# A change to a kernel

A Trainium2 kernel in Tile for eight cores. Each change is traced through the code before it is run; then its result is given, and at the end why.

## The inputs

From the reference program:

~~~python
D_MODEL = 1024
BATCH = 1
SEQ = 2048
DEPTH = 2
N_META = 16
BLOCK = 128
META_PAD = BLOCK - N_META
HEAD_DIM = 64
ROPE_THETA = 10000.0
NORM_EPS = 1e-6
NEG_INF = -1e30
SWA_HEADS = D_MODEL // (2 * HEAD_DIM)
SWA_KV_HEADS = SWA_HEADS // 4
SWA_GROUP = SWA_HEADS // SWA_KV_HEADS
SWA_WINDOW = 128
SWA_WIDTH = SWA_HEADS * HEAD_DIM
SWA_KV_WIDTH = SWA_KV_HEADS * HEAD_DIM
CONV_CHANNELS = D_MODEL // 2
CONV_WIDTH = 31
CONV_LN_EPS = 1e-5
SB_HEADS = D_MODEL // HEAD_DIM
SB_WIDTH = SB_HEADS * HEAD_DIM
AB_SPLITS = (SWA_WIDTH, SWA_KV_WIDTH, SWA_KV_WIDTH, SWA_WIDTH, 2 * CONV_CHANNELS, CONV_CHANNELS)
AB_IN = sum(AB_SPLITS)
AB_MIX = SWA_WIDTH + CONV_CHANNELS
SB_SPLITS = (SB_WIDTH, SB_WIDTH, SB_WIDTH, SB_WIDTH)
SB_IN = sum(SB_SPLITS)
N_EVEN = (DEPTH + 1) // 2
N_ODD = DEPTH // 2
kernel_name = "hybrid_swa_conformer_stickbreaking_trunk"
_drawn_inputs = setup_float32
def setup_float32(seed: int = 0) -> dict:
    key = jax.random.key(0)
    ks = jax.random.split(key, 16)
    f32 = jnp.float32
    nrm = lambda k, s: jax.random.normal(k, s, dtype=f32)
    return {
        "x": nrm(ks[0], (BATCH, SEQ, D_MODEL)),
        "meta_tokens": nrm(ks[1], (N_META, D_MODEL)),
        "ab_pre_norm": 1.0 + 0.05 * nrm(ks[2], (N_EVEN, D_MODEL)),
        "ab_w_in": nrm(ks[3], (N_EVEN, D_MODEL, AB_IN)) * D_MODEL ** -0.5,
        "ab_sinks": nrm(ks[4], (N_EVEN, SWA_HEADS)),
        "ab_conv_w": nrm(ks[5], (N_EVEN, CONV_WIDTH, CONV_CHANNELS)) * CONV_WIDTH ** -0.5,
        "ab_conv_b": 0.02 * nrm(ks[6], (N_EVEN, CONV_CHANNELS)),
        "ab_conv_ln_g": 1.0 + 0.05 * nrm(ks[7], (N_EVEN, CONV_CHANNELS)),
        "ab_conv_ln_b": 0.02 * nrm(ks[8], (N_EVEN, CONV_CHANNELS)),
        "ab_w_pw2": nrm(ks[9], (N_EVEN, CONV_CHANNELS, CONV_CHANNELS)) * CONV_CHANNELS ** -0.5,
        "ab_w_out": nrm(ks[10], (N_EVEN, AB_MIX, D_MODEL)) * AB_MIX ** -0.5,
        "ab_post_norm": 1.0 + 0.05 * nrm(ks[11], (N_EVEN, D_MODEL)),
        "sb_pre_norm": 1.0 + 0.05 * nrm(ks[12], (N_ODD, D_MODEL)),
        "sb_w_in": nrm(ks[13], (N_ODD, D_MODEL, SB_IN)) * D_MODEL ** -0.5,
        "sb_w_out": nrm(ks[14], (N_ODD, SB_WIDTH, D_MODEL)) * SB_WIDTH ** -0.5,
        "sb_post_norm": 1.0 + 0.05 * nrm(ks[15], (N_ODD, D_MODEL)),
    }
def setup_float32(seed=0):
    import zlib
    import numpy as np
    out = dict(_drawn_inputs(seed))
    spreads = {}
    factors = {'ab_sinks': 8.0, 'ab_conv_ln_b': 3.337}
    for name, (base, spread) in spreads.items():
        noise = np.random.default_rng([zlib.crc32(name.encode()), seed]).standard_normal(out[name].shape)
        drawn = base * np.exp(spread * noise) if base else spread * noise
        out[name] = __import__('jax').numpy.asarray(drawn.astype(out[name].dtype))
    for name, factor in factors.items():
        out[name] = (out[name] * factor).astype(out[name].dtype)
    return out
def setup_inputs():
    return {k: jnp.asarray(v).astype(jnp.bfloat16) for k, v in setup_float32(0).items()}
~~~

## The kernel

This version passes the check below.

~~~python
from contextlib import ExitStack
import numpy as np
import ml_dtypes
import concourse.bass as bass
import concourse.tile as tile
from concourse import mybir
from concourse.kernels.custom_comms.mesh import tile_mesh_allgather_device
from concourse.libnrt import PhysicalAddress
from concourse.replica_groups import get_dma_mask_from_physical, logical_to_physical_core_id
F32 = mybir.dt.float32
BF = mybir.dt.bfloat16
I32 = mybir.dt.int32
ACT = mybir.ActivationFunctionType
ALU = mybir.AluOpType
AX = mybir.AxisListType
GROUPS = [list(range(8))]
NEG = -1e30
LEFT = 2.0 ** -36
def input_shard_spec():
    return {}
def _consts():
    bf = ml_dtypes.bfloat16
    half = 32
    inv = 10000.0 ** (-np.arange(half, dtype=np.float64) / half)
    rope = np.zeros((8, 128, 2, 400), np.float32)
    for r in range(8):
        pos = np.concatenate([16 + 256 * r - 128 + np.arange(384), np.arange(16)]).astype(np.float64)
        ang = inv[:, None] * pos[None, :]
        rope[r, :, 0] = np.tile(np.cos(ang), (4, 1))
        rope[r, :, 1] = np.tile(np.sin(ang), (4, 1))
    rot = np.zeros((128, 128), np.float32)
    for h in range(2):
        for i in range(32):
            rot[64 * h + i, 64 * h + 32 + i] = -1.0
            rot[64 * h + 32 + i, 64 * h + i] = 1.0
    qi = np.arange(128)[:, None]
    kj = np.arange(128)[None, :]
    m0 = np.zeros((8, 128, 2, 272), np.float32)
    m0[:, :, :, 16:144] = np.where(kj > qi, 0.0, NEG)[None, :, None]
    m0[:, :, :, 144:272] = np.where(kj <= qi, 0.0, NEG)[None, :, None]
    m0[0, :, 0, 16:144] = NEG
    mm = np.where(np.arange(16)[None, :] <= np.arange(16)[:, None], 0.0, NEG).astype(np.float32)
    pad = np.zeros((8, 128, 256), np.float32)
    for row in (0, 64):
        pad[0, row, 0:112] = -1e9
        pad[0, row, 128:240] = -1e9
    flag = np.zeros((8, 128, 2), np.float32)
    flag[1:, :, 0] = 1.0
    flag[0, :, 1] = 1.0
    cmask = np.zeros((128, 32), np.float32)
    cmask[np.arange(128), np.arange(128) % 32] = 0.5
    packa = np.zeros((128, 304), np.float32)
    packa[:, 0:128] = np.eye(128)
    packa[:, 128:256] = rot.T
    packa[:, 256:288] = cmask
    packa[0:16, 288:304] = mm
    packb = np.concatenate([rope.reshape(8, 128, 800), m0.reshape(8, 128, 544), flag, pad[:, :, 0:128]], axis=2)
    fbias = np.zeros((8, 17, 128, 2), np.float32)
    for r in range(8):
        for t in range(16):
            fbias[r, t, :, 0] = 0.0 if t <= 2 * r - 2 else 1e9
            fbias[r, t, :, 1] = 0.0 if t <= 2 * r - 1 else 1e9
        fbias[r, 16, :, 0] = 0.0 if r else 1e9
    return dict(fbias=fbias.reshape(136, 128, 2), packa=packa.astype(bf), packb=packb.astype(bf))
def _peer(arm, rank):
    phys = logical_to_physical_core_id(arm.logical - arm.logical % 8 + rank)
    return PhysicalAddress.from_phys(phys), get_dma_mask_from_physical(arm.pa.phys, phys)
def _engines_from(arm, rank):
    phys = logical_to_physical_core_id(arm.logical - arm.logical % 8 + rank)
    return bin(get_dma_mask_from_physical(phys, arm.pa.phys)).count("1")
def kernel(tc, ins, outs):
    nc = tc.nc
    out = outs[0]
    C = _consts()
    cd = {k: nc.inline_tensor(v, name="k_" + k) for k, v in C.items()}
    pid = nc.partition_id()
    x = ins["x"]
    POOL, SP = mybir.EngineType.Pool, mybir.EngineType.SP
    gath_in = nc.dram_tensor("gath_in", [2, 128, 1024], BF)
    gath = nc.dram_tensor("gath", [9, 2, 128, 1024], BF)
    cwdram = nc.dram_tensor("cwdram", [4, 8, 512], BF)
    ubd = [nc.dram_tensor("ubd%d" % j, [256, 336], BF) for j in range(2)]
    import contextlib
    with contextlib.ExitStack() as st:
        cpool = st.enter_context(tc.sbuf_pool(name="const", bufs=1))
        keep = st.enter_context(tc.sbuf_pool(name="keep", bufs=1))
        psA = st.enter_context(tc.psum_pool(name="psA", bufs=2))
        psB = st.enter_context(tc.psum_pool(name="psB", bufs=1))
        psT = st.enter_context(tc.psum_pool(name="psT", bufs=1))
        l0 = contextlib.ExitStack()
        xp = l0.enter_context(tc.sbuf_pool(name="xp", bufs=1))
        xin = xp.tile([128, 3, 1024], BF, name="xin")
        xm = xp.tile([16, 1024], BF, name="xm")
        hstart = (pid * 256 + 1920) % 2048
        nc.sync.dma_start(out=xin[:, 1, :], in_=x[0, bass.ds(pid * 256, 128), :])
        nc.sync.dma_start(out=xin[:, 2, :], in_=x[0, bass.ds(pid * 256 + 128, 128), :])
        nc.sync.dma_start(out=xin[:, 0, :], in_=x[0, bass.ds(hstart, 128), :])
        packa = cpool.tile([128, 304], BF, name="packa")
        nc.scalar.dma_start(out=packa[:], in_=cd["packa"][:, :])
        ident, rotT, cmask, mm = packa[:, 0:128], packa[:, 128:256], packa[:, 256:288], packa[0:16, 288:304]
        vecs = cpool.tile([28, 128], BF, name="vecs")
        vl = [("ab_pre_norm", 8), ("ab_conv_b", 4), ("ab_conv_ln_g", 4), ("ab_conv_ln_b", 4), ("sb_pre_norm", 8)]
        vo = [0, 8, 12, 16, 20]
        nc.scalar.dma_start(out=vecs[0:8, :], in_=ins["ab_pre_norm"][0, :].rearrange("(c p) -> c p", p=128))
        nc.scalar.dma_start(out=xm[:], in_=ins["meta_tokens"][:, :])
        sink = cpool.tile([128, 8], BF, name="sink")
        nc.scalar.dma_start(out=sink[:], in_=ins["ab_sinks"][0, :].partition_broadcast(128))
        w_in_d = ins["ab_w_in"][0].rearrange("(c p) n -> p c n", p=128)
        w0 = l0.enter_context(tc.sbuf_pool(name="w0", bufs=1))
        lw = contextlib.ExitStack()
        win = lw.enter_context(tc.sbuf_pool(name="win", bufs=1, side="right"))
        wq = win.tile([128, 8, 768], BF, name="wq")
        wglu = win.tile([128, 8, 1024], BF, name="wglu")
        wga = win.tile([128, 8, 512], BF, name="wga")
        wgb = win.tile([128, 8, 512], BF, name="wgb")
        packb = cpool.tile([128, 1474], BF, name="packb")
        nc.sync.dma_start(out=packb[:], in_=cd["packb"][bass.ds(pid, 1)].rearrange("o p a -> (o p) a"))
        rope = packb[:, 0:800].rearrange("p (a t) -> p a t", a=2)
        m0 = packb[:, 800:1344].rearrange("p (a t) -> p a t", a=2)
        pad = packb[:, 1346:1474]
        nc.sync.dma_start(out=wq[:], in_=w_in_d[:, :, 0:768])
        nc.sync.dma_start(out=wglu[:], in_=w_in_d[:, :, 1280:2304])
        cwr = cpool.tile([128, 4, 32], BF, name="cwr")
        nc.sync.dma_start(out=wga[:], in_=w_in_d[:, :, 768:1280])
        nc.sync.dma_start(out=wgb[:], in_=w_in_d[:, :, 2304:2816])
        wpw = w0.tile([128, 4, 512], BF, name="wpw")
        wo0 = w0.tile([128, 8, 1024], BF, name="wo0")
        gpost = cpool.tile([128, 2, 1024], BF, name="gpost")
        w1d = ins["sb_w_in"][0].rearrange("(c p) n -> p c n", p=128)
        mhalf = cpool.tile([128, 4], F32, name="mhalf")
        nc.gpsimd.memset(mhalf[:], -0.5)
        onesb = cpool.tile([128, 128], BF, name="onesb")
        nc.vector.memset(onesb[:], 1.0)
        onesf = cpool.tile([128, 128], F32, name="onesf")
        identf = cpool.tile([128, 128], F32, name="identf")
        flag = cpool.tile([128, 2], F32, name="flag")
        kT1 = keep.tile([128, 3, 8, 128], BF, name="kT1")
        v1 = keep.tile([128, 3, 1024], BF, name="v1")
        mtu = keep.tile([128, 8, 16], BF, name="mtu")
        mt = keep.tile([128, 8, 128], BF, name="mt")
        vec = cpool.tile([128, 28], F32, name="vec")
        GAB, CB, LG, LB, GSB = 0, 8, 12, 16, 20
        def rstd_of(dst, ss, n, p=128):
            t = keep.tile([128, 4], F32, name="rs_tmp", tag="rs_tmp", bufs=4)
            nc.vector.tensor_scalar(t[:p, :n], ss, 1.0 / 1024, 1e-6, ALU.mult, ALU.add)
            nc.gpsimd.tensor_tensor(dst, t[:p, :n], mhalf[:p, :n], ALU.pow)
        a0 = l0.enter_context(tc.sbuf_pool(name="a0", bufs=1))
        hnT = a0.tile([128, 8, 400], BF, name="hnT")
        sq = a0.tile([128, 1024], BF, name="sq")
        ss0 = a0.tile([128, 4], F32, name="ss0")
        rs0 = a0.tile([128, 4], F32, name="rs0")
        nc.vector.memset(ss0[:], 1.0)
        def proj(ps, w, col, t0, t1, rhs=hnT):
            for c in range(8):
                nc.tensor.matmul(ps, w(c, col), rhs[:, c, t0:t1], start=(c == 0), stop=(c == 7))
        def w_lin(t):
            return lambda c, col: t[:, c, col:col + 128]
        qT = a0.tile([128, 4, 272], BF, name="qT")
        kT = a0.tile([128, 2, 400], BF, name="kT")
        def rope_out(dst, ps, t0, t1, n):
            qb = a0.tile([128, 400], BF, name="qb", tag="qb", bufs=2)
            nc.scalar.copy(qb[:, :n], ps)
            ps2 = psB.tile([128, 512], F32, name="ps2", tag="b")
            nc.tensor.matmul(ps2[:, :n], rotT, qb[:, :n], start=True, stop=True)
            t1_ = a0.tile([128, 400], BF, name="r1", tag="r1", bufs=2)
            t2_ = a0.tile([128, 400], BF, name="r2", tag="r2", bufs=2)
            nc.vector.tensor_tensor(t1_[:, :n], qb[:, :n], rope[:, 0, t0:t1], ALU.mult)
            nc.vector.tensor_tensor(t2_[:, :n], ps2[:, :n], rope[:, 1, t0:t1], ALU.mult)
            nc.vector.tensor_tensor(dst, t1_[:, :n], t2_[:, :n], ALU.add)
        ub = a0.tile([128, 4, 336], BF, name="ub")
        nc.vector.memset(ub[:, :, 286:316], 0.0)
        nc.vector.memset(ub[:, :, 332:336], 0.0)
        xs4 = a0.tile([128, 16, 330], BF, name="xs4")
        def f_q(i):
            ps = psA.tile([128, 512], F32, name="psq", tag="a")
            proj(ps[:, :272], w_lin(wq), 128 * i, 128, 400)
            rope_out(qT[:, i, :], ps[:, :272], 128, 400, 272)
        v0 = a0.tile([128, 4, 128], BF, name="v0")
        wkd = a0.tile([128, 8, 2, 2, 64], BF, name="wkd")
        xt = [(xin[:, 1, :], 128, 128), (xin[:, 2, :], 128, 256), (xm[:], 16, 384), (xin[:, 0, :], 128, 0)]
        ET = mybir.EngineType
        with tc.manual_schedule(engines={ET.PE, ET.DVE, ET.Pool, ET.Activation, ET.SP}):
            vps = psT.tile([128, 152], BF, name="vps", tag="t")
            nc.tensor.transpose(vps[:, 0:8], vecs[0:8, :], ident[0:8, 0:8])
            nc.vector.tensor_copy(vec[:, 0:8], vps[:, 0:8])
            for i, (t, p, c0) in enumerate(xt):
                nc.scalar.activation(sq[:p, :], t, ACT.Square, accum_out=ss0[:p, i:i + 1])
                rstd_of(rs0[:p, i:i + 1], ss0[:p, i:i + 1], 1, p)
            def x_out(i, tp):
                t, p, c0 = xt[i]
                nc.vector.tensor_tensor(hnT[:, 0:5, c0:c0 + p], tp[:, 0:5, :p], vec[:, GAB:GAB + 5].unsqueeze(2).to_broadcast([128, 5, p]), ALU.mult)
                for c in range(5, 8):
                    nc.scalar.activation(hnT[:, c, c0:c0 + p], tp[:, c, :p], ACT.Copy, scale=vec[:, GAB + c:GAB + c + 1])
            prev = None
            for i, (t, p, c0) in enumerate(xt):
                xn = a0.tile([128, 1024], BF, name="xn", tag="xn", bufs=2)
                nc.vector.tensor_scalar(xn[:p, :], t, rs0[:p, i:i + 1], None, ALU.mult)
                tp = psA.tile([128, 8, 128], BF, name="tp", tag="a")
                for c in range(8):
                    nc.tensor.transpose(tp[:, c, :p], xn[:p, 128 * c:128 * c + 128], ident[:p, :p])
                if prev:
                    x_out(i - 1, prev)
                prev = tp
            x_out(3, prev)
            nc.gpsimd.tensor_copy(wkd[:, :, :, 0, :], wq[:, :, 512:640].rearrange("p c (k d) -> p c k d", k=2))
            nc.vector.tensor_copy(wkd[:, :, :, 1, :], wq[:, :, 512:640].rearrange("p c (k d) -> p c k d", k=2))
            f_q(0)
            for k in range(2):
                ps = psA.tile([128, 512], F32, name="psk", tag="a")
                proj(ps[:, :400], lambda c, kk: wkd[:, c, kk].rearrange("p a d -> p (a d)"), k, 0, 400)
                rope_out(kT[:, k, :], ps[:, :400], 0, 400, 400)
            ps = psA.tile([128, 512], F32, name="psv", tag="a")
            for t in range(4):
                p = 128 if t < 3 else 16
                for c in range(8):
                    nc.tensor.matmul(ps[:p, 128 * t:128 * t + 128], hnT[:, c, 128 * t:128 * t + p], wq[:, c, 640:768], start=(c == 0), stop=(c == 7))
            nc.scalar.copy(v0[:, 0:3, :], ps[:, 0:384].rearrange("p (t d) -> p t d", t=3))
            nc.scalar.copy(v0[:16, 3, :], ps[:16, 384:512])
            for o, (k, n) in list(zip(vo, vl))[1:]:
                nc.scalar.dma_start(out=vecs[o:o + n, :], in_=ins[k][0, :].rearrange("(c p) -> c p", p=128))
            nc.scalar.dma_start(out=cwdram[:, 0:7, :], in_=ins["ab_conv_w"][0, 0:28].rearrange("(q s) c -> s q c", s=4))
            nc.scalar.dma_start(out=cwdram[0:3, 7, :], in_=ins["ab_conv_w"][0, 28:31])
            nc.scalar.dma_start(out=cwdram[3:4, 7, :], in_=ins["ab_conv_w"][0, 30:31])
            nc.sync.dma_start(out=wpw[:], in_=ins["ab_w_pw2"][0].rearrange("(c p) n -> p c n", p=128))
            nc.sync.dma_start(out=cwr[:], in_=cwdram[:, :, :].rearrange("s q (g c) -> (q g) s c", c=32))
            nc.sync.dma_start(out=wo0[:], in_=ins["ab_w_out"][0].rearrange("(c p) n -> p c n", p=128))
            for j, k in enumerate(("ab_post_norm", "sb_post_norm")):
                nc.sync.dma_start(out=gpost[:, j, :], in_=ins[k][0, :].partition_broadcast(128))
            nc.gpsimd.memset(onesf[:], 1.0)
            nc.gpsimd.memset(kT1[:, 0], 0.0)
            nc.gpsimd.memset(v1[:, 0], 0.0)
            nc.gpsimd.memset(mt[:], 0.0)
            nc.gpsimd.tensor_copy(identf[:], ident)
            nc.gpsimd.tensor_copy(flag[:], packb[:, 1344:1346])
        def f_vec():
            vps = psT.tile([128, 152], BF, name="vps", tag="t")
            nc.tensor.transpose(vps[:, 0:28], vecs[:], ident[0:28, 0:28])
            nc.vector.tensor_copy(vec[:, 8:28], vps[:, 8:28])
        def f_glu(i):
            psb = psA.tile([128, 512], F32, name="psgb", tag="a")
            proj(psb[:, :302], w_lin(wglu), 512 + 128 * i, 98, 400)
            tb = a0.tile([128, 302], BF, name="tb", tag="tb", bufs=2)
            nc.scalar.activation(tb[:], psb[:, :302], ACT.Tanh, scale=0.5)
            psa = psA.tile([128, 512], F32, name="psga", tag="a")
            proj(psa[:, :302], w_lin(wglu), 128 * i, 98, 400)
            nc.vector.scalar_tensor_tensor(ub[:, i, 0:286], tb[:, 0:286], 1.0, psa[:, 0:286], ALU.add, ALU.mult)
            nc.vector.scalar_tensor_tensor(ub[:, i, 316:332], tb[:, 286:302], 1.0, psa[:, 286:302], ALU.add, ALU.mult)
            if i % 2 == 1:
                j = i - 1
                nc.vector.tensor_scalar(ub[:, j:j + 2, 0:30], ub[:, j:j + 2, 0:30], flag[:, 0:1], None, ALU.mult)
                nc.vector.scalar_tensor_tensor(ub[:, j:j + 2, 14:30], ub[:, j:j + 2, 316:332], flag[:, 1:2], ub[:, j:j + 2, 14:30], ALU.mult, ALU.add)
                ud = ubd[j // 2]
                nc.sync.dma_start(out=ud[:, :].rearrange("(i p) t -> p i t", p=128), in_=ub[:, j:j + 2, :])
                for s in range(4):
                    nc.sync.dma_start(out=xs4[32 * s:32 * s + 32, 4 * j:4 * j + 8, :], in_=ud[:, s:s + 330].rearrange("(g c) t -> c g t", c=32))
        ga = a0.tile([128, 4, 272], BF, name="ga")
        gb = a0.tile([128, 4, 272], BF, name="gb")
        def f_gate(w, g, i):
            ps = psA.tile([128, 512], F32, name="psg", tag="a")
            proj(ps[:, :272], w_lin(w), 128 * i, 128, 400)
            tg = a0.tile([128, 272], BF, name="tg", tag="tg", bufs=2)
            nc.scalar.activation(tg[:], ps[:, :272], ACT.Tanh, scale=0.5)
            nc.vector.scalar_tensor_tensor(g[:, i, :], tg[:], 1.0, ps[:, :272], ALU.add, ALU.mult)
        mixT = a0.tile([128, 8, 272], BF, name="mixT")
        nsink = cpool.tile([128, 8], F32, name="nsink")
        nc.vector.tensor_scalar(nsink[:], sink[:], -1.0, None, ALU.mult)
        state = {}
        def at_a(i, qb):
            kv = i // 2
            np_ = 128 if qb < 2 else 16
            nk = 272 if qb < 2 else 16
            q0 = 128 * qb
            sc = psB.tile([128, 2, 512], F32, name="sc", tag="b2", bufs=2)
            for h in range(2):
                r = slice(64 * h, 64 * h + 64)
                nc.tensor.matmul(sc[:np_, h, 0:16], qT[r, i, q0:q0 + np_], kT[r, kv, 384:400], start=True, stop=(qb < 2), skip_group_check=True)
                if qb < 2:
                    nc.tensor.matmul(sc[:, h, 16:272], qT[r, i, q0:q0 + 128], kT[r, kv, q0:q0 + 256], start=True, stop=False, skip_group_check=True)
            for h in range(2):
                if qb < 2:
                    nc.tensor.matmul(sc[:, h, 16:272], ident, m0[:, qb, 16:272], start=False, stop=True, skip_group_check=True)
                else:
                    nc.tensor.matmul(sc[:16, h, 0:16], ident[0:16, 0:16], mm, start=False, stop=True, skip_group_check=True)
            nm = a0.tile([128, 2], F32, name="nm", tag="nm", bufs=3)
            nc.vector.tensor_reduce(nm[:np_], sc[:np_, :, 0:nk], AX.X, ALU.max, negate=True)
            m_ = a0.tile([128, 2], F32, name="m_", tag="m_", bufs=3)
            ns = nsink[:np_, 2 * i:2 * i + 2]
            nc.vector.scalar_tensor_tensor(m_[:np_], nm[:np_], 0.125, ns, ALU.mult, ALU.min)
            p_ = a0.tile([128, 2, 272], BF, name="p_", tag="p_", bufs=3)
            rsum = a0.tile([128, 4], F32, name="rsum", tag="rsum", bufs=3)
            dsk = a0.tile([128, 2], F32, name="dsk", tag="dsk", bufs=3)
            nc.vector.tensor_tensor(dsk[:np_], m_[:np_], ns, ALU.subtract)
            for h in range(2):
                nc.scalar.activation(p_[:np_, h, 0:nk], sc[:np_, h, 0:nk], ACT.Exp, bias=m_[:np_, h:h + 1], scale=0.125, accum_out=rsum[:np_, h:h + 1])
            nc.scalar.activation(rsum[:np_, 2:4], dsk[:np_], ACT.Exp)
            nc.vector.tensor_tensor(dsk[:np_], rsum[:np_, 0:2], rsum[:np_, 2:4], ALU.add)
            rd = a0.tile([128, 2], F32, name="rd", tag="rd", bufs=3)
            nc.vector.reciprocal(rd[:np_], dsk[:np_])
            for h in range(2):
                nc.vector.tensor_scalar(p_[:np_, h, 0:nk], p_[:np_, h, 0:nk], rd[:np_, h:h + 1], None, ALU.mult)
            state[i, qb] = p_
        def at_b(i, qb):
            p_ = state[i, qb]
            np_ = 128 if qb < 2 else 16
            tp = psT.tile([128, 2, 3, 128], BF, name="tpp", tag="t")
            pT = a0.tile([128, 2, 3, 128], BF, name="pT", tag="pT", bufs=2)
            for h in range(2):
                nc.tensor.transpose(tp[:16, h, 0, :np_], p_[:np_, h, 0:16], ident[:np_, :np_])
                if qb < 2:
                    nc.tensor.transpose(tp[:, h, 1, :], p_[:, h, 16:144], ident)
                    nc.tensor.transpose(tp[:, h, 2, :], p_[:, h, 144:272], ident)
            nc.scalar.copy(pT[:16, :, 0, :np_], tp[:16, :, 0, :np_])
            if qb < 2:
                nc.vector.tensor_copy(pT[:, :, 1:3, :], tp[:, :, 1:3, :])
            state[i, qb] = pT
        def at_c(i, qb):
            pT = state.pop((i, qb))
            vr = slice(64 * (i // 2), 64 * (i // 2) + 64)
            np_ = 128 if qb < 2 else 16
            q0 = 128 * qb
            o = psB.tile([128, 512], F32, name="o0", tag="b")
            for h in range(2):
                r = slice(64 * h, 64 * h + 64)
                nc.tensor.matmul(o[r, 0:np_], v0[0:16, 3, vr], pT[:16, h, 0, :np_], start=True, stop=(qb == 2))
                if qb < 2:
                    nc.tensor.matmul(o[r, 0:128], v0[:, qb, vr], pT[:, h, 1, :], start=False, stop=False)
                    nc.tensor.matmul(o[r, 0:128], v0[:, qb + 1, vr], pT[:, h, 2, :], start=False, stop=True)
            nc.vector.scalar_tensor_tensor(mixT[:, i, q0:q0 + np_], o[:, 0:np_], 0.5, ga[:, i, q0:q0 + np_], ALU.mult, ALU.mult)
        yb = a0.tile([128, 4, 272], BF, name="yb")
        cws = a0.tile([128, 8, 16], F32, name="cws")
        cwd = a0.tile([128, 16, 8, 32], BF, name="cwd")
        def f_cw():
            tpw = psT.tile([128, 128], BF, name="tpw", tag="t")
            nc.tensor.transpose(tpw[:], cwr[:].rearrange("p s c -> p (s c)"), ident)
            nc.scalar.copy(cws[:].rearrange("p q g -> p (q g)"), tpw[:])
            nc.gpsimd.memset(cws[96:128, 7, :], 0.0)
        def f_cwd(i):
            nc.gpsimd.tensor_tensor(
                cwd[:, 4 * i:4 * i + 4],
                cmask.unsqueeze(1).unsqueeze(1).to_broadcast([128, 4, 8, 32]),
                cws[:].rearrange("p q g -> p g q")[:, 4 * i:4 * i + 4].unsqueeze(3).to_broadcast([128, 4, 8, 32]), ALU.mult)
        def f_conv(i):
            ps = psA.tile([128, 512], F32, name="psc", tag="a")
            for q in range(8):
                for g in range(4):
                    nc.tensor.matmul(ps[32 * g:32 * g + 32, :302], cwd[:, 4 * i + g, q, :], xs4[:, 4 * i + g, 4 * q:4 * q + 302], start=(q == 0), stop=(q == 7), skip_group_check=True, tile_position=(0, 32 * g))
            nc.scalar.activation(yb[:, i, 0:256], ps[:, 0:256], ACT.Identity, bias=vec[:, CB + i:CB + i + 1])
            nc.scalar.activation(yb[:, i, 256:272], ps[:, 286:302], ACT.Identity, bias=vec[:, CB + i:CB + i + 1])
        mean = a0.tile([128, 272], BF, name="mean")
        xc = a0.tile([128, 4, 272], BF, name="xc")
        sqc = a0.tile([128, 4, 272], BF, name="sqc")
        c2 = a0.tile([128, 4, 272], BF, name="c2")
        def f_ln1():
            mps = psA.tile([128, 512], F32, name="mps", tag="a")
            for i in range(4):
                nc.tensor.matmul(mps[:, :272], onesb[:], yb[:, i, :], start=(i == 0), stop=(i == 3))
            nc.scalar.activation(mean[:], mps[:, :272], ACT.Copy, scale=1.0 / 512)
            nc.vector.tensor_tensor(xc[:], yb[:], mean[:].unsqueeze(1).to_broadcast([128, 4, 272]), ALU.subtract)
            nc.vector.tensor_tensor(sqc[:], xc[:], xc[:], ALU.mult)
        def f_ln2():
            vps2 = psB.tile([128, 512], F32, name="vps2", tag="b")
            for t in range(3):
                p = 128 if t < 2 else 16
                for i in range(4):
                    nc.tensor.matmul(vps2[:p, t:t + 1], sqc[:, i, 128 * t:128 * t + p], onesb[:, 0:1], start=(i == 0), stop=(i == 3))
            var = a0.tile([128, 4], F32, name="var")
            nc.gpsimd.memset(var[:], 1.0)
            nc.vector.tensor_scalar(var[:, 0:2], vps2[:, 0:2], 1.0 / 512, 1e-5, ALU.mult, ALU.add)
            nc.vector.tensor_scalar(var[:16, 2:3], vps2[:16, 2:3], 1.0 / 512, 1e-5, ALU.mult, ALU.add)
            rv = a0.tile([128, 4], F32, name="rv")
            nc.gpsimd.tensor_tensor(rv[:, 0:3], var[:, 0:3], mhalf[:, 0:3], ALU.pow)
            rb = psA.tile([128, 512], F32, name="rb", tag="a")
            for t in range(3):
                p = 128 if t < 2 else 16
                dg = a0.tile([128, 128], F32, name="dg", tag="dg", bufs=2)
                nc.vector.tensor_scalar(dg[:p, :p], identf[:p, :p], rv[:p, t:t + 1], None, ALU.mult)
                nc.tensor.matmul(rb[:, 128 * t:128 * t + p], onesf[:p, :], dg[:p, :p], start=True, stop=True)
            state["rb"] = rb
        def f_ln3():
            rb = state["rb"]
            nc.vector.tensor_tensor(xc[:], xc[:], rb[:, 0:272].unsqueeze(1).to_broadcast([128, 4, 272]), ALU.mult)
            for i in range(4):
                nc.vector.tensor_scalar(xc[:, i, :], xc[:, i, :], vec[:, LG + i:LG + i + 1], vec[:, LB + i:LB + i + 1], ALU.mult, ALU.add)
            for i in range(2):
                nc.scalar.activation(sqc[:, 2 * i:2 * i + 2], xc[:, 2 * i:2 * i + 2], ACT.Tanh, scale=0.5)
                nc.vector.scalar_tensor_tensor(c2[:, 2 * i:2 * i + 2], sqc[:, 2 * i:2 * i + 2], 1.0, xc[:, 2 * i:2 * i + 2], ALU.add, ALU.mult)
        def f_ln4():
            for j in range(4):
                ps = psA.tile([128, 512], F32, name="psp", tag="a")
                for i in range(4):
                    nc.tensor.matmul(ps[:, :272], wpw[:, i, 128 * j:128 * j + 128], c2[:, i, :], start=(i == 0), stop=(i == 3))
                nc.vector.scalar_tensor_tensor(mixT[:, 4 + j, :], ps[:, :272], 0.25, gb[:, j, :], ALU.mult, ALU.mult)
        ys = {}
        def wout0(t, cs):
            p = 128 if t < 2 else 16
            if t not in ys:
                ys[t] = psB.tile([128, 2, 512], F32, name="y", tag="b2", bufs=2)
            for n in range(2):
                for c in cs:
                    nc.tensor.matmul(ys[t][:p, n, :], mixT[:, c, 128 * t:128 * t + p], wo0[:, c, 512 * n:512 * n + 512], start=(c == 0), stop=(c == 7), skip_group_check=True)
        units = [(i, qb) for i in range(4) for qb in (0, 1, 2)]
        F = lambda f, *a: (lambda: f(*a))
        plan = {
            0: [F(f_glu, 0), F(f_q, 1)], 1: [F(f_glu, 1), F(f_gate, wga, ga, 0)], 2: [F(f_glu, 2), F(f_q, 2)], 3: [F(f_glu, 3)],
            4: [F(f_gate, wga, ga, 1), F(f_q, 3)], 5: [F(f_conv, 0)], 6: [F(f_conv, 1), F(f_gate, wga, ga, 2)], 7: [F(f_conv, 2)], 8: [F(f_conv, 3), F(f_gate, wga, ga, 3)],
            9: [F(f_ln1), F(f_gate, wgb, gb, 0)], 10: [F(f_gate, wgb, gb, 1)], 11: [F(f_ln2), F(f_gate, wgb, gb, 2)],
            12: [F(f_ln3), F(f_gate, wgb, gb, 3)],
        }
        with tc.manual_schedule(engines={mybir.EngineType.PE}):
            for n in range(len(units) + 3):
                todo = plan.get(n, [])
                if n < len(units):
                    at_a(*units[n])
                if n == 2:
                    f_vec()
                    f_cw()
                    for i in range(4):
                        f_cwd(i)
                for f in todo[0:1]:
                    f()
                if 2 <= n <= len(units) + 1:
                    at_b(*units[n - 2])
                for f in todo[1:]:
                    f()
                if n >= 3:
                    at_c(*units[n - 3])
        lw.close()
        wl1 = st.enter_context(tc.sbuf_pool(name="wl1", bufs=1, side="right", reuse_waits="tile"))
        w1 = [wl1.tile([128, 8, 1024], BF, name="w1_%d" % j) for j in range(3)]
        for j in (1, 0, 2):
            nc.sync.dma_start(out=w1[j][:], in_=w1d[:, :, 1024 * j:1024 * (j + 1)])
        wout0(1, range(4))
        f_ln4()
        wout0(0, range(4))
        h1 = keep.tile([128, 2, 1024], F32, name="h1")
        h1nT = keep.tile([128, 8, 256], BF, name="h1nT")
        st1 = keep.tile([128, 16], F32, name="st1")
        hds = {}
        def n_a(t):
            p = 128 if t < 2 else 16
            y = ys[t][:p].rearrange("p a b -> p (a b)")
            sqt = a0.tile([128, 1024], BF, name="sqt", tag="sqt", bufs=2)
            nc.scalar.activation(sqt[:p], y, ACT.Square, accum_out=st1[:p, 4 * t:4 * t + 1])
            rstd_of(st1[:p, 4 * t + 1:4 * t + 2], st1[:p, 4 * t:4 * t + 1], 1, p)
        def n_b(t):
            p = 128 if t < 2 else 16
            y = ys[t][:p].rearrange("p a b -> p (a b)")
            yg = a0.tile([128, 1024], F32, name="yg", tag="yg", bufs=2)
            if t == 2:
                hds[2] = a0.tile([16, 1024], F32, name="hm")
            hd, xs = (h1[:, t, :], xin[:, 1 + t, :]) if t < 2 else (hds[2][:], xm[:])
            hds[t] = hd
            sqt = a0.tile([128, 1024], BF, name="sqt", tag="sqt", bufs=2)
            s2 = a0.tile([128, 2], F32, name="s2", tag="s2", bufs=2)
            for n in range(2):
                cs = slice(512 * n, 512 * n + 512)
                nc.vector.scalar_tensor_tensor(yg[:p, cs], y[:, cs], st1[:p, 4 * t + 1:4 * t + 2], gpost[:p, 0, cs], ALU.mult, ALU.mult)
                nc.vector.tensor_tensor(hd[:, cs], yg[:p, cs], xs[:, cs], ALU.add)
                nc.scalar.activation(sqt[:p, cs], hd[:, cs], ACT.Square, accum_out=s2[:p, n:n + 1])
            nc.vector.tensor_tensor(st1[:p, 4 * t + 2:4 * t + 3], s2[:p, 0:1], s2[:p, 1:2], ALU.add)
            rstd_of(st1[:p, 4 * t + 3:4 * t + 4], st1[:p, 4 * t + 2:4 * t + 3], 1, p)
        def n_c(t):
            p = 128 if t < 2 else 16
            hn = a0.tile([128, 1024], BF, name="hn", tag="hn", bufs=2)
            rs = st1[:p, 4 * t + 3:4 * t + 4]
            nc.scalar.activation(hn[:p, 0:512], hds[t][:, 0:512], ACT.Copy, scale=rs)
            nc.vector.tensor_scalar(hn[:p, 512:1024], hds[t][:, 512:1024], rs, None, ALU.mult)
            tp = psT.tile([128, 8, 128], BF, name="tp1", tag="t")
            for c in range(8):
                nc.tensor.transpose(tp[:, c, :p], hn[:p, 128 * c:128 * c + 128], ident[:p, :p])
            k = 3 if t < 2 else 0
            dst = h1nT[:, :, 128 * t:128 * t + 128] if t < 2 else mtu[:]
            nc.vector.tensor_tensor(dst[:, k:8], tp[:, k:8, :p], vec[:, GSB + k:GSB + 8].unsqueeze(2).to_broadcast([128, 8 - k, p]), ALU.mult)
            for c in range(k):
                nc.scalar.activation(dst[:, c], tp[:, c, :], ACT.Copy, scale=vec[:, GSB + c:GSB + c + 1])
        wout0(1, range(4, 8))
        n_a(1)
        wout0(0, range(4, 8))
        n_a(0)
        n_b(1)
        n_b(0)
        n_c(1)
        n_c(0)
        wout0(2, range(8))
        n_a(2)
        n_b(2)
        n_c(2)
        nc.vector.tensor_scalar(mt[:, :, 112:128], mtu[:], flag[:, 1:2], None, ALU.mult)
        l0.close()
        wl3 = st.enter_context(tc.sbuf_pool(name="wl3", bufs=1))
        wg1 = wl3.tile([128, 8, 1024], BF, name="wg1")
        nc.sync.dma_start(out=wg1[:], in_=w1d[:, :, 3072:4096])
        wo1 = wl3.tile([128, 8, 1024], BF, name="wo1")
        nc.sync.dma_start(out=wo1[:], in_=ins["sb_w_out"][0].rearrange("(c p) n -> p c n", p=128))
        a1 = st.enter_context(tc.sbuf_pool(name="a1", bufs=1))
        qT1 = a1.tile([128, 8, 256], BF, name="qT1")
        gT1 = a1.tile([128, 8, 256], BF, name="gT1")
        one_c = a1.tile([128, 4, 257], BF, name="one_c")
        nc.gpsimd.memset(one_c[:], 0.0)
        nc.gpsimd.memset(one_c[:, :, 256:257], 1.0)
        wts = []
        for b in range(3):
            wt = a1.tile([128, 4, 257], F32, name="wt%d" % b)
            nc.gpsimd.memset(wt[:, :, 256:257], 0.0)
            wts.append(wt)
        def kown(i, t):
            ps = psA.tile([128, 512], F32, name="psk1", tag="a")
            proj(ps[:, :128], w_lin(w1[1]), 128 * i, 128 * t, 128 * t + 128, h1nT)
            nc.scalar.copy(kT1[:, 1 + t, i, :], ps[:, :128])
        def qown(i):
            ps = psA.tile([128, 512], F32, name="psq1", tag="a")
            proj(ps[:, :256], w_lin(w1[0]), 128 * i, 0, 256, h1nT)
            nc.scalar.copy(qT1[:, i, :], ps[:, :256])
        def vown(t, ns=(0, 1)):
            for n in ns:
                ps = psA.tile([128, 512], F32, name="psv1", tag="a")
                for c in range(8):
                    nc.tensor.matmul(ps[:], h1nT[:, c, 128 * t:128 * t + 128], w1[2][:, c, 512 * n:512 * n + 512], start=(c == 0), stop=(c == 7))
                nc.scalar.copy(v1[:, 1 + t, 512 * n:512 * n + 512], ps[:])
        def gproj(i):
            ps = psA.tile([128, 512], F32, name="psg1", tag="a")
            proj(ps[:, :256], w_lin(wg1), 128 * i, 0, 256, h1nT)
            sg = a1.tile([128, 256], BF, name="sg", tag="sg", bufs=2)
            nc.scalar.activation(sg[:], ps[:, :256], ACT.Sigmoid)
            gx = a1.tile([128, 256], F32, name="gx", tag="gx", bufs=2)
            nc.scalar.copy(gx[:], ps[:, :256])
            nc.gpsimd.tensor_tensor(gT1[:, i, :], sg[:], gx[:], ALU.mult)
        def kmeta():
            ps = psA.tile([128, 512], F32, name="pskm", tag="a")
            for i in range(8):
                proj(ps[:, 16 * i:16 * i + 16], w_lin(w1[1]), 128 * i, 112, 128, mt)
            kx = kT1[:, 0, :, 112:128]
            nc.vector.tensor_tensor(kx, kx, ps[:, 0:128].rearrange("p (i t) -> p i t", i=8), ALU.add)
        def vmeta():
            ps = psA.tile([128, 512], F32, name="psvm", tag="a")
            for i in range(8):
                proj(ps[:, 16 * i:16 * i + 16], w_lin(w1[2]), 128 * i, 112, 128, mt)
            nc.scalar.copy(vt[:, :, 112:128], ps[:, 0:128].rearrange("p (i t) -> p i t", i=8))
            tp = psT.tile([128, 8, 128], BF, name="tpv", tag="t")
            for i in range(8):
                nc.tensor.transpose(tp[:, i, :], vt[:, i, :], ident)
            nc.vector.tensor_tensor(v1[:, 0], v1[:, 0], tp[:].rearrange("p i t -> p (i t)"), ALU.add)
        pl = a1.tile([128, 2, 16], F32, name="pl")
        avs = {}
        cnt = [0]
        dummy = a1.tile([1, 1], F32, name="dummy")
        fl = a1.tile([128, 4], F32, name="fl")
        fli = a1.tile([1, 2], I32, name="fli")
        def older_flag():
            nc.vector.tensor_reduce(fl[:, 0:2], pl[:], AX.X, ALU.max)
            nc.vector.scalar_tensor_tensor(fl[:, 2:3], fl[:, 0:1], flag[:, 0:1], fl[:, 1:2], ALU.mult, ALU.max)
            nc.vector.tensor_scalar(fl[:, 3:4], fl[:, 2:3], LEFT, None, ALU.is_gt)
            fp = psT.tile([1, 1], F32, name="fp", tag="t")
            nc.tensor.matmul(fp[:], onesf[:, 0:1], fl[:, 3:4], start=True, stop=True)
            nc.vector.tensor_copy(fli[:, 0:1], fp[:])
        def older_keys(qb, some):
            qs = slice(128 * qb, 128 * qb + 128)
            D = lambda a, n: bass.ds(a, n)
            def keys(K, V, nk, bias):
                n1 = nk + 1
                with tc.For_i(0, 4, 1) as g:
                    z = psB.tile([128, 4, 256], F32, name="zf", tag="b2", bufs=2)
                    qk = a1.tile([128, 2, 2, 128], BF, name="qk", tag="qk")
                    nc.vector.tensor_copy(qk[:, 0], qT1[:, D(2 * g, 2), qs])
                    nc.vector.tensor_copy(qk[:, 1, :, :nk], K[:, D(2 * g, 2), :])
                    for hh in range(4):
                        r = slice(64 * (hh // 2), 64 * (hh // 2) + 64)
                        nc.tensor.matmul(z[:, hh, :nk], qk[r, 0, hh % 2, :], qk[r, 1, hh % 2, :nk], start=True, stop=True, skip_group_check=True)
                    w = a1.tile([128, 4 * 257], F32, name="wf", tag="P", bufs=2)[:, 0:4 * n1]
                    P = a1.tile([128, 4 * 257], F32, name="Pf", tag="P", bufs=2)[:, 0:4 * n1]
                    d = a1.tile([128, 1024], F32, name="df", tag="yg1", bufs=1)[:, 0:4 * n1]
                    w4, P4, d4 = (t.rearrange("p (a t) -> p a t", a=4) for t in (w, P, d))
                    nc.vector.memset(w, 0.0)
                    nc.scalar.activation(w4[:, :, 0:nk], z[:, :, 0:nk], ACT.Sigmoid, scale=-0.125, bias=bias)
                    nc.vector.memset(d, 0.0)
                    left = pl[:, qb, D(4 * g, 4)]
                    nc.vector.tensor_copy(d4[:, :, nk], left)
                    nc.vector.tensor_tensor_scan(P[:, ::-1], w[:, ::-1], d[:, ::-1], 1.0, ALU.mult, ALU.add)
                    nc.vector.tensor_copy(left, P4[:, :, 0])
                    a_ = a1.tile([128, 4, 128], BF, name="af", tag="af", bufs=1)
                    nc.vector.tensor_tensor(a_[:, :, 0:nk], P4[:, :, 1:n1], P4[:, :, 0:nk], ALU.subtract)
                    tp = psT.tile([128, 4, 128], BF, name="tpf", tag="t")
                    for hh in range(4):
                        nc.tensor.transpose(tp[:nk, hh, :], a_[:, hh, 0:nk], ident)
                    aT = a1.tile([128, 4, 128], BF, name="aTf", tag="aTf", bufs=1)
                    nc.scalar.copy(aT[:nk], tp[:nk])
                    vg = a1.tile([128, 256], BF, name="vg", tag="vg")
                    nc.vector.tensor_copy(vg[:nk], V[:nk, D(256 * g, 256)])
                    o = psB.tile([128, 2, 128], F32, name="of", tag="b")
                    for ii in range(2):
                        for hh in range(2):
                            nc.tensor.matmul(o[64 * hh:64 * hh + 64, ii, :], vg[:nk, 128 * ii + 64 * hh:128 * ii + 64 * hh + 64], aT[:nk, 2 * hh + ii, :], start=True, stop=True, skip_group_check=True)
                    t_ = a1.tile([128, 2, 128], F32, name="tf", tag="tf")
                    nc.vector.tensor_tensor(t_[:], o[:], gT1[:, D(2 * g, 2), qs], ALU.mult)
                    m = mix1[:, D(2 * g, 2), qs]
                    nc.vector.tensor_tensor(m, m, t_[:], ALU.add)
            def kv(h, nk):
                K = a1.tile([128, 8, 128], BF, name="Kf", tag="sqt1", bufs=1)
                V = a1.tile([128, 1024], BF, name="Vf", tag="Vf", bufs=1)
                with tc.For_i(0, 8, 1) as i:
                    ps = psA.tile([128, 512], F32, name="pskf", tag="a")
                    for c in range(8):
                        nc.tensor.matmul(ps[:, :nk], w1[1][:, c, D(128 * i, 128)], h[:, c, :], start=(c == 0), stop=(c == 7))
                    nc.scalar.copy(K[:, D(i, 1), :nk].rearrange("p a t -> p (a t)"), ps[:, :nk])
                    ps = psA.tile([128, 512], F32, name="psvf", tag="a")
                    for c in range(8):
                        nc.tensor.matmul(ps[:nk, 0:128], h[:, c, :], w1[2][:, c, D(128 * i, 128)], start=(c == 0), stop=(c == 7))
                    nc.scalar.copy(V[:nk, D(128 * i, 128)], ps[:nk, 0:128])
                return K[:, :, :nk], V
            with tc.If(some > 0), tc.For_i(0, 17, 1) as j:
                t = (32 - j) % 17
                fb = a1.tile([128, 2], F32, name="fb", tag="fb")
                nc.sync.dma_start(out=fb[:], in_=cd["fbias"][bass.ds(pid * 17 + t, 1)].rearrange("o p u -> (o p) u"))
                h = a1.tile([128, 8, 128], BF, name="hf", tag="vt")
                nc.sync.dma_start(out=h[:].rearrange("p c t -> p (c t)"), in_=gath[:, :, :, :].rearrange("r u p f -> (r u) p f")[bass.ds(t, 1)].rearrange("o p f -> (o p) f"))
                K, V = kv(h, 128)
                keys(K, V, 128, fb[:, qb:qb + 1])
        og1 = w1[0]
        og0 = a1.tile([128, 2, 8, 512], BF, name="og0")
        def sb_a(g, qb):
            z = psB.tile([128, 4, 256], F32, name="z", tag="b2", bufs=2)
            for hh in range(4):
                i, r = 2 * g + hh % 2, slice(64 * (hh // 2), 64 * (hh // 2) + 64)
                nc.tensor.matmul(z[:, hh, :], qT1[r, i, 128 * qb:128 * qb + 128], kT1[r, qb:qb + 2, i, :], start=True, stop=(qb == 1), skip_group_check=True)
                if qb == 0:
                    nc.tensor.matmul(z[:, hh, 0:128], onesb[r, :], pad[r, :], start=False, stop=True, skip_group_check=True)
            w = wts[cnt[0] % 3]
            cnt[0] += 1
            nc.scalar.activation(w[:, :, 0:256], z[:], ACT.Sigmoid, scale=-0.125)
            nc.gpsimd.affine_select(out=w[:, :, 128:256], in_=w[:, :, 128:256], pattern=[[0, 4], [-1, 128]], compare_op=ALU.is_gt, fill=1.0, base=0, channel_multiplier=1)
            P = a1.tile([128, 4, 257], F32, name="P", tag="P", bufs=2)
            flat = lambda t: t[:].rearrange("p a t -> p (a t)")[:, ::-1]
            nc.vector.tensor_tensor_scan(flat(P), flat(w), flat(one_c), 1.0, ALU.mult, ALU.add)
            a_ = a1.tile([128, 4, 256], BF, name="a_", tag="a_", bufs=3)
            nc.vector.tensor_tensor(a_[:], P[:, :, 1:257], P[:, :, 0:256], ALU.subtract)
            nc.vector.tensor_copy(pl[:, qb, 4 * g:4 * g + 4], P[:, :, 0])
            avs[g, qb] = a_
        def sb_b(g, qb):
            a_ = avs[g, qb]
            tp = psT.tile([128, 4, 2, 128], BF, name="tpa", tag="t")
            for hh in range(4):
                for b in range(2):
                    nc.tensor.transpose(tp[:, hh, b, :], a_[:, hh, 128 * b:128 * b + 128], ident)
            aT = a1.tile([128, 4, 2, 128], BF, name="aT", tag="aT", bufs=4)
            nc.scalar.copy(aT[:], tp[:])
            avs[g, qb] = aT
        mix1 = a1.tile([128, 8, 256], BF, name="mix1")
        def sb_c(u, qb):
            o = psB.tile([128, 4, 128], F32, name="o1", tag="b")
            for g in (2 * u, 2 * u + 1):
                aT = avs.pop((g, qb))
                for ii in range(2):
                    i = 2 * g + ii
                    for hh in range(2):
                        r = slice(64 * hh, 64 * hh + 64)
                        for b in range(2):
                            nc.tensor.matmul(o[r, i % 4, :], v1[:, qb + b, 128 * i + 64 * hh:128 * i + 64 * hh + 64], aT[:, 2 * hh + ii, b, :], start=(b == 0), stop=(b == 1), skip_group_check=True)
            nc.vector.tensor_tensor(mix1[:, 4 * u:4 * u + 4, 128 * qb:128 * qb + 128], o[:], gT1[:, 4 * u:4 * u + 4, 128 * qb:128 * qb + 128], ALU.mult)
        vt = a1.tile([128, 8, 128], BF, name="vt", tag="vtm")
        nc.vector.memset(vt[:], 0.0)
        mtp = a1.tile([128, 8, 128], BF, name="mtp", tag="ot", bufs=2)
        nc.vector.memset(mtp[:], 0.0)
        nc.vector.tensor_copy(mtp[:, :, 112:128], mtu[:])
        nc.sync.dma_start(out=gath[8, 0], in_=mtp[:].rearrange("p c t -> p (c t)"))
        pool_order = ExitStack()
        pool_order.enter_context(tc.manual_schedule(engines={POOL, mybir.EngineType.DVE}))
        with tc.collective(replica_groups=GROUPS, shared_outs=[kT1[:, 0], v1[:, 0]], sems=2, alternate_barrier_sems=True) as cc:
            def send_halo(sem, dst, src):
                for arm in tc.SwitchCoreId([POOL], n=128):
                    r = arm.logical % 8
                    if r < 7:
                        pa, mask = _peer(arm, r + 1)
                        cc.remote_dma(dst, src, remote_sem=sem, pid=pa.pnc, routing_id=pa.rid, dma_engine_mask=mask)
                    else:
                        cc.wait_entry_barrier(synchronizes=[dst])
                    if r > 0:
                        cc.wait_inc(sem, _engines_from(arm, r - 1), acquire=[dst])
            for i in range(8):
                kown(i, 1)
            send_halo(cc.sems[0], kT1[:, 0].rearrange("p i t -> p (i t)"), kT1[:, 2].rearrange("p i t -> p (i t)"))
            for i in range(8):
                qown(i)
                kown(i, 0)
                if i == 0:
                    nc.scalar.activation(dummy[:], qT1[0:1, 0, 0:1], ACT.Sigmoid)
                if i == 5:
                    kmeta()
                if i % 2:
                    sb_a(i // 2, 1)
            sb_a(0, 0)
            vown(1)
            send_halo(cc.sems[1], v1[:, 0], v1[:, 2])
        for t in range(2):
            nc.sync.dma_start(out=gath_in[t].rearrange("p (c t) -> p c t", c=8), in_=h1nT[:, :, 128 * t:128 * t + 128])
        tile_mesh_allgather_device(tc, gath[0:8], gath_in[:, :, :], replica_groups=GROUPS)
        sb_b(0, 1)
        sb_a(1, 0)
        vown(0, (0,))
        sb_b(1, 1)
        vown(0, (1,))
        sb_a(2, 0)
        sb_b(2, 1)
        ys1 = {}
        def wout1(t, n, cs=range(8)):
            if t not in ys1:
                ys1[t] = psB.tile([128, 2, 512], F32, name="y1", tag="b2", bufs=2)
            for c in cs:
                nc.tensor.matmul(ys1[t][:, n, :], mix1[:, c, 128 * t:128 * t + 128], wo1[:, c, 512 * n:512 * n + 512], start=(c == 0), stop=(c == 7), skip_group_check=True)
        ss1 = {}
        def squares(t):
            y = ys1[t]
            sqt = a1.tile([128, 1024], BF, name="sqt1", tag="sqt1", bufs=1)
            ssf = a1.tile([128, 4], F32, name="ssf", tag="ssf", bufs=2)
            yf = y[:].rearrange("p a b -> p (a b)")
            for n in range(2):
                cs = slice(512 * n, 512 * n + 512)
                nc.scalar.activation(sqt[:, cs], yf[:, cs], ACT.Square, accum_out=ssf[:, 2 + n:3 + n])
            ss1[t] = ssf
        def post1(t):
            yf, ssf = ys1[t][:].rearrange("p a b -> p (a b)"), ss1[t]
            nc.vector.tensor_tensor(ssf[:, 0:1], ssf[:, 2:3], ssf[:, 3:4], ALU.add)
            rstd_of(ssf[:, 1:2], ssf[:, 0:1], 1)
            yg = a1.tile([128, 1024], F32, name="yg1", tag="yg1", bufs=1)
            ot = a1.tile([128, 1024], BF, name="ot", tag="ot", bufs=2)
            for n in range(2):
                cs = slice(512 * n, 512 * n + 512)
                nc.vector.scalar_tensor_tensor(yg[:, cs], yf[:, cs], ssf[:, 1:2], gpost[:, 1, cs], ALU.mult, ALU.mult)
                nc.vector.tensor_tensor(ot[:, cs], yg[:, cs], h1[:, t, cs], ALU.add)
                if t == 0 or n == 1:
                    collect(t, ot, slice(512 * n * (1 - t), 512 * n + 512), n * (1 - t))
        gproj(0)
        sb_b(3, 1)
        gproj(1)
        sb_a(3, 0)
        sb_b(0, 0)
        for i in range(2, 6):
            gproj(i)
        sb_b(1, 0)
        older_flag()
        sb_c(0, 1)
        gproj(6)
        gproj(7)
        sb_c(1, 1)
        vmeta()
        sb_b(2, 0)
        with tc.collective(replica_groups=GROUPS, shared_outs=[og0[:], og1[:]], sems=3) as cc:
            def collect(t, ot, cs, piece):
                land = (og0[:, piece], og1[:])[t]
                slot = (lambda r: og0[:, piece, r, :], lambda r: og1[:, r, :])[t]
                sem = cc.sems[2 * t + piece]
                for arm in tc.SwitchCoreId([POOL, SP], n=128):
                    r = arm.logical % 8
                    if r:
                        pa, mask = _peer(arm, 0)
                        cc.remote_dma(slot(r), ot[:, cs], remote_sem=sem, pid=pa.pnc, routing_id=pa.rid, dma_engine_mask=mask)
                    else:
                        cc.wait_entry_barrier(synchronizes=[land])
                        cc.wait_inc(sem, sum(_engines_from(arm, s) for s in range(1, 8)), acquire=[land])
                        dst = out[0].rearrange("(r t p) d -> t p r d", t=2, p=128)[t, :, :, cs]
                        nc.sync.dma_start(out=dst[:, 0, :], in_=ot[:, cs])
                        nc.sync.dma_start(out=dst[:, 1:8, :], in_=land[:, 1:8, :])
            pool_order.close()
            some = nc.values_load(fli[0:1, 0:1], min_val=0, max_val=128)
            older_keys(1, some)
            wout1(1, 0)
            sb_b(3, 0)
            sb_c(0, 0)
            wout1(1, 1)
            squares(1)
            sb_c(1, 0)
            older_keys(0, some)
            post1(1)
            wout1(0, 0)
            wout1(0, 1)
            squares(0)
            post1(0)
~~~

## The check

Each version is built for the chip and then run in the instruction-level simulator with its race detector on. The run must end, and the outputs must be finite and agree with the reference within bounds. A version can fail by a data race, a semaphore race, a deadlock, NaN or inf, wrong values, a read of memory that it has not written, or a refusal by the build. The simulator fills memory that was never written with NaN and refuses most reads of bytes that still belong to an earlier tile. Tile gives a tile its slot at its first write; tiles of one tag take their slots in the order in which the code first writes them, while other ready work may be reordered; a deadlock over slots is found when the kernel is built.

## Change 1, to the kernel above

~~~diff
--- before.py
+++ after.py
@@ -550,9 +550,9 @@
             nc.vector.tensor_reduce(fl[:, 0:2], pl[:], AX.X, ALU.max)
             nc.vector.scalar_tensor_tensor(fl[:, 2:3], fl[:, 0:1], flag[:, 0:1], fl[:, 1:2], ALU.mult, ALU.max)
             nc.vector.tensor_scalar(fl[:, 3:4], fl[:, 2:3], LEFT, None, ALU.is_gt)
-            fp = psT.tile([1, 1], F32, name="fp", tag="t")
-            nc.tensor.matmul(fp[:], onesf[:, 0:1], fl[:, 3:4], start=True, stop=True)
-            nc.vector.tensor_copy(fli[:, 0:1], fp[:])
+            fp = psA.tile([128, 512], F32, name="fp", tag="a")[0:1, 0:1]
+            nc.tensor.matmul(fp, onesf[:, 0:1], fl[:, 3:4], start=True, stop=True)
+            nc.vector.tensor_copy(fli[:, 0:1], fp)
         def older_keys(qb, some):
             qs = slice(128 * qb, 128 * qb + 128)
             D = lambda a, n: bass.ds(a, n)
@@ -732,12 +732,12 @@
         sb_b(3, 1)
         gproj(1)
         sb_a(3, 0)
+        sb_c(0, 1)
         sb_b(0, 0)
         for i in range(2, 6):
             gproj(i)
         sb_b(1, 0)
         older_flag()
-        sb_c(0, 1)
         gproj(6)
         gproj(7)
         sb_c(1, 1)
~~~

### Trace

1. The diff, hunk by hunk.
   - Hunk 1, `older_flag`: `fp` moves from psT tag "t" (a [1, 1] tile) to psA tag "a", a [128, 512] F32 tile sliced to `[0:1, 0:1]`. The `[:]` on the matmul output and on the copy source goes away.
   - Hunk 2, first part: `sb_c(0, 1)` is added after `sb_a(3, 0)` and before `sb_b(0, 0)`. It touches psB tag "b", `v1`, the `aT` tiles, `gT1` and `mix1`.
   - Hunk 2, second part: the old `sb_c(0, 1)` after `older_flag()` is removed.

2. Legality of the new `fp`. [128, 512] F32 is 2048 bytes per partition, one bank, the same as every other "a" tile. The matmul takes `onesf[:, 0:1]` (K=128, M=1) and `fl[:, 3:4]` (N=1), so its output is [1, 1], which matches the slice. `nc.vector.tensor_copy(fli[:, 0:1], fp)` reads one fp32 on partition 0 and writes I32 in SBUF, as before. The name now holds a slice, and both uses take it directly, as `tensor_reduce` takes other slices. PSUM space does not grow, because tag "a" already has two one-bank slots.

3. Does the new user of "a" close a slot cycle? First writes on tag "a" run gproj(2), (3), (4), (5), then fp, then gproj(6), gproj(7). gproj(5) frees its slot through its two ACT reads, and fp frees its own through the DVE copy. The DVE order is fixed by `manual_schedule(engines={POOL, DVE})`. Before the fp copy, DVE has kmeta's add, the sb_a work, the sb_c(0, 1) product and the three `fl` operations. The product needs PE matmuls on psB "b" and nothing from fp. No cycle shows here.

4. Do the `aT` slots still turn over? `bufs=4`: sb_b(0,1), (1,1), (2,1) and (3,1) fill all four. sb_b(0, 0) is the fifth and takes the slot of (0,1), whose readers are the matmuls of sb_c(0, 1). Those matmuls now stand ahead of it in the code, so the wait is on earlier work. sb_b(1, 0) takes the slot of (1,1), also read by sb_c(0, 1). sb_b(2, 0) comes after sb_c(1, 1), which frees (2,1). No wait runs backwards.

5. Keys of `avs` at the moved call. u=0, qb=1 gives g = 0 and 1, and `avs.pop((0, 1))` and `avs.pop((1, 1))` return the `aT` tiles stored by sb_b(0, 1) and sb_b(1, 1). Both calls stand earlier. The `v1` blocks read are 1 and 2, for `qb + b` = 1, 2. `vown(0, (0,))`, `vown(0, (1,))` and `vown(1)` write both. The halo block 0 is not touched.

6. The PSUM half of sb_c(0, 1): `o` is [128, 4, 128] F32, one bank. i = 0..3 with hh = 0, 1 fill all four columns blocks on both 64-row halves. Each region starts with b=0 and ends with b=1. The whole of `o[:]` is written before the DVE read.

7. The other operand is `gT1[:, 4 * u:4 * u + 4, 128 * qb:128 * qb + 128]`, which is `gT1[:, 0:4, 128:256]`. Who writes those chunks? Only `nc.gpsimd.tensor_tensor(gT1[:, i, :], sg[:], gx[:], ALU.mult)` in `gproj(i)` does. No memset of `gT1` exists.
   - Ahead of the moved call: gproj(0) and gproj(1), so chunks 0 and 1 are written.
   - gproj(2) to gproj(5) run in `for i in range(2, 6)`, two lines after the moved call.
   - Chunks 2 and 3 therefore have no writer before the read.
   In the old place all of gproj(0..5) came earlier in the code.

8. Can scheduling rescue the read? Dependencies follow the traced order, so gproj(2)'s write to chunk 2 is a write after the read and waits for it. The DVE product cannot be held for a writer that is traced later. The read is thus of unwritten bytes on every schedule and on all eight cores.

9. What do those bytes hold? `gT1` is in pool `a1`, opened after `l0.close()` on space that xp, w0 and a0 used. The 4 KiB of `gT1` sits behind `wl3`'s 32 KiB and `qT1`'s 4 KiB. xp and w0 together take about 28 KiB, so the range falls in the old a0 space. The bytes would belong to an earlier tile, which the simulator refuses; where never written, they would be NaN. Either way this is met at the read itself, ahead of any output.

10. Remaining place: `mix1[:, 0:4, 128:256]` is written at the new point and updated by `older_keys(1, some)` later, so that order is unchanged. sb_c(1, 1) still follows gproj(7), so its chunks 4..7 are ready.

11. Weighing: the `fp` move and the slot order close. The moved `sb_c(0, 1)` reads `gT1` chunks 2 and 3 before gproj(2) and gproj(3) write them. This is certain and comes before any NaN or wrong value could reach an output. The forecast is a failure by reading memory that its tile has not written.

Verdict before the run: it reads memory that it has not written, or goes out of bounds (chance of passing: 2 in 100).

### Result

The version read memory that it had not written, or went out of bounds.

~~~text
concourse.bass_interp.WorkerFailure: Worker process crashed during simulation: 1 (exit code 1), 4 (exit code 1), 5 (exit code 1), 8 (exit code 1)
Worker 1 raised RuntimeError: Attempt to read data for sbuf tensor gT1_1485 (id: 209) accessed memory that's potentially conflicting with
- qT_171 (line 158, id: 34)
(The other workers' errors are in this exception's `raised`, and on stderr.)
~~~

## Trying a fix

Steps 7 to 9 found this fault. The refused `gT1_1485` (id 209) is `gT1` in the moved product; `qT_171` (line 158, id 34) is the a0 tile `qT`, the earlier owner step 9 expected. Four workers, 1, 4, 5 and 8, are listed as crashed.

~~~diff
--- before.py
+++ after.py
@@ -733,7 +733,9 @@
         gproj(1)
         sb_a(3, 0)
+        for i in range(2, 4):
+            gproj(i)
         sb_c(0, 1)
         sb_b(0, 0)
-        for i in range(2, 6):
+        for i in range(4, 6):
             gproj(i)
         sb_b(1, 0)
~~~

gproj(0) to gproj(3) now write chunks 0 to 3 before `sb_c(0, 1)` reads them, and that call still precedes `sb_b(0, 0)`. First writes on tags "a", "aT", "t" and "b" keep their order. The new risk is a wait cycle: `sb_a(3, 0)` needs the `a_` slot read by the transposes of `sb_b(0, 0)`. Those need only psT, not the DVE product, so the order closes. No space is added, and a pass is likely. Chance of passing: 91 in 100.

The patched version passed the check.

The run confirms that the patch cures the fault in the simulator; the patched version was not run on a chip. The early `sb_c(0, 1)` and the `fp` move both stay, though neither was run alone. Given up is only the place directly after `sb_a(3, 0)`: the product now waits for gproj(2) and gproj(3), which it needs. Step 9 expected the old a0 space and named no tile. The printed lines show no other place to mend.

## Why change 1 failed

The rule comes from the code and the message: bytes of a tile that only this core writes need, for a read such as this DVE product, a writer earlier in the trace than their first read. Before the change, `for i in range(2, 6)` stood ahead of `sb_c(0, 1)` and supplied it. A chip would be harmed, though not run: the product would use a closed layer-0 tile's data, likely old queries, as gates, putting wrong numbers in `mix1` and so in the output.

The trace in hindsight. The forecast was right. Step 7 decided it, by listing the writers of the chunks against the new place of the call; step 8 holds too, since no later write can come first. Step 9 left open whether the bytes were an earlier tile's or never written. The message settles that for worker 1, the only one whose error is printed: they belong to a tile of `a0`, as the estimate of the space suggested. Step 8 claims all eight cores, and the code is the same for all, but the message lists four workers. The patched version keeps the `fp` move to tag "a" and the early `sb_c(0, 1)`, so the closures in steps 2 to 6 stand in the simulator.

To carry over. When a call that consumes several chunks of a tile is moved earlier among the calls that fill it, list the chunks it reads and check that the producer of each one still stands before it.
